# A change to a kernel

A Trainium2 kernel in raw Bass. Each change is traced through the code before it is run; then its result is given, and at the end why.

## The inputs

From the reference program:

~~~python
D_MODEL = 1024
BATCH = 1
SEQ = 128
DEPTH = 2
DEC_BATCH = 1
DEC_SEQ = 1024
PAST_LEN = 128
GRID_W = 64
N_HEADS = 8
N_KV_HEADS = 2
HEAD_DIM = 64
ATTN_WIDTH = N_HEADS * HEAD_DIM
KV_WIDTH = N_KV_HEADS * HEAD_DIM
POOL_WIDTH = D_MODEL - ATTN_WIDTH
POOL_WINDOWS = (2, 4, 8, 16)
N_POOL_GROUPS = len(POOL_WINDOWS)
POOL_GROUP = POOL_WIDTH // N_POOL_GROUPS
FOURIER_WIDTH = D_MODEL // 4
N_FOURIER_GROUPS = 4
FOURIER_GROUP = FOURIER_WIDTH // N_FOURIER_GROUPS
CONV_WIDTH = D_MODEL - FOURIER_WIDTH
CONV_K = 3
D_FF = 2816
FFN_CONV_K = 3
ROPE_THETA = 10000.0
Q_BLOCK = 128
LN_EPS = 1e-6
RMS_EPS = 1e-6
N_EVEN = (DEPTH + 1) // 2
N_ODD = DEPTH // 2
N_ATTN_LAYERS = N_EVEN
IN_EVEN = ATTN_WIDTH + 2 * KV_WIDTH + POOL_WIDTH
IN_ODD = 3 * CONV_WIDTH + FOURIER_WIDTH
DEEPNORM_ALPHA = (2 * DEPTH) ** 0.25
DEEPNORM_BETA = (8 * DEPTH) ** -0.25
kernel_name = 'hybrid_diffusion_prefix_trunk_step'
_drawn_inputs = setup_inputs
def setup_inputs(seed: int = 0) -> dict:
    key = jax.random.key(seed)
    ks = iter(jax.random.split(key, 32))
    def nrm(shape, scale):
        return jax.random.normal(next(ks), shape, jnp.float32) * scale
    D = D_MODEL
    return {
        'x_prompt': nrm((BATCH, SEQ, D), 1.0),
        'x_sample': nrm((DEC_BATCH, DEC_SEQ, D), 1.0),
        'cache_k': nrm((DEC_BATCH, N_ATTN_LAYERS, PAST_LEN, N_KV_HEADS, HEAD_DIM), 1.0),
        'cache_v': nrm((DEC_BATCH, N_ATTN_LAYERS, PAST_LEN, N_KV_HEADS, HEAD_DIM), 1.0),
        'c': nrm((DEC_BATCH, D), 1.0),
        'c_ctx': nrm((D,), 1.0),
        'w_ada': nrm((DEPTH, D, 6 * D), D ** -0.5),
        'b_ada': nrm((DEPTH, 6 * D), 0.02),
        'w_in_even': nrm((N_EVEN, D, IN_EVEN), D ** -0.5),
        'q_norm_g': 1.0 + nrm((N_EVEN, HEAD_DIM), 0.02),
        'k_norm_g': 1.0 + nrm((N_EVEN, HEAD_DIM), 0.02),
        'w_pool': nrm((N_EVEN, N_POOL_GROUPS, POOL_GROUP, POOL_GROUP), POOL_GROUP ** -0.5),
        'pool_scale': 1.0 + nrm((N_EVEN, POOL_WIDTH), 0.02),
        'w_in_odd': nrm((N_ODD, D, IN_ODD), D ** -0.5),
        'conv_w': nrm((N_ODD, CONV_K, CONV_WIDTH), CONV_K ** -0.5),
        'conv_b': nrm((N_ODD, CONV_WIDTH), 0.02),
        'w_out': nrm((DEPTH, D, D), D ** -0.5 * DEEPNORM_BETA),
        'w_up': nrm((DEPTH, D, 2 * D_FF), D ** -0.5),
        'ffn_conv_w': nrm((DEPTH, FFN_CONV_K, D_FF), FFN_CONV_K ** -0.5),
        'ffn_conv_b': nrm((DEPTH, D_FF), 0.02),
        'w_down': nrm((DEPTH, D_FF, D), D_FF ** -0.5 * DEEPNORM_BETA),
        'ln_g': 1.0 + nrm((DEPTH, 2, D), 0.02),
        'ln_b': nrm((DEPTH, 2, D), 0.02),
    }
def setup_inputs(seed=0):
    import zlib
    import numpy as np
    out = dict(_drawn_inputs(seed))
    spreads = {}
    factors = {'cache_k': 8.0,
     'cache_v': 8.0,
     'q_norm_g': 8.0,
     'pool_scale': 25.532,
     'conv_b': 8.0,
     'ffn_conv_b': 8.0}
    for name, (base, spread) in spreads.items():
        noise = np.random.default_rng([zlib.crc32(name.encode()), seed]).standard_normal(out[name].shape)
        drawn = base * np.exp(spread * noise) if base else spread * noise
        out[name] = __import__('jax').numpy.asarray(drawn.astype(out[name].dtype))
    for name, factor in factors.items():
        out[name] = (out[name] * factor).astype(out[name].dtype)
    return out
~~~

## The kernel

This version passes the check below. Parts that the changes do not touch are left out, as marked.

~~~python
from contextlib import ExitStack
import numpy as np
import concourse.bass as bass
from concourse import mybir
F32 = mybir.dt.float32
F32R = mybir.dt.float32r
ALU = mybir.AluOpType
ACT = mybir.ActivationFunctionType
AX_X = mybir.AxisListType.X
P = 128
D = 1024
KD = D // P
CTX, LAT, PAST = 128, 1024, 128
TOK = CTX + LAT
NT = TOK // P
# ... lines 16 to 18 left out
HD, NH, NKV = 64, 8, 2
G = NH // NKV
AW = NH * HD
# ... lines 22 to 36 left out
PPW = TOK + 24
# ... lines 38 to 43 left out
D_QKV = 0
# ... lines 45 to 57 left out
QL = LAT // 4
QUARTERS = (0, 2, 1, 3)
POS_BANKS = (3, 4, 5, 7)
ADA_SLOTS = 6
CHUNKS = (0, 1, 3, 4)
# ... lines 63 to 75 stand in the diff
ADA_ALL = 24
LATE_CHUNKS = {(m // 3, m % 3): ADA_LATE - 1 + m for m in range(1, 12)}
LATE_SLOTS = 6
QUADS = 4
ADA_ROWS = 2 * QUADS
def constants():
    con = np.zeros((P, NCON), np.float32)
    con[:, C_ID:C_ID + P] = np.eye(P)
    for g, w in enumerate(WINDOWS):
        for j in range(8):
            con[:, C_EDGE + 16 * g + j] = w / (min(j + w // 2, CTX) - max(j - w // 2, 0))
            t = CTX - 8 + j
            con[:, C_EDGE + 16 * g + 8 + j] = w / (min(t + w // 2, CTX) - max(t - w // 2, 0))
# ... lines 89 to 110 left out
    cc, cs = table(CTX)
# ... lines 112 to 117 left out
def build(nc, t):
    ctx = ExitStack()
    with ctx:
        base = (nc.sbuf_base + 31) // 32 * 32
# ... lines 122 to 124 left out
        def at(name, shape, dt, off):
            return nc.alloc_sbuf_tensor_at(name, shape, dt, offset=off)
# ... lines 127 to 136 left out
        act_a = at("act_a", [P, KD, 2, TOK], F32R, off_a)
        act_b = at("act_b", [P, KD, 2, TOK], F32R, off_b)
        con = fixed("con", [P, NCON])
        cols = fixed("cols", [P, 2, 4, KD, 2])
# ... lines 141 to 143 left out
        stats = fixed("stats", [P, 4, 48])
        small = fixed("small", [P, 64])
        off_raw_u = end[0]
        raw_u = fixed("raw_u", [P, 2, KD, P])
        raw_d = fixed("raw_d", [P, 2, D])
        off_uw = end[0]
        uw = fixed("uw", [P, 2, 2, KD, P], F32R)
        off_s = end[0]
        dw = at("dw", [P, 2, 2, D], F32R, off_s)
        ident = con[:, C_ID:C_ID + P]
        eps = con[:, C_EPS:C_EPS + 1]
        ln_y = at("ln_y", [P, 3, D], F32, off_s)
        ln_z = at("ln_z", [P, D], F32, off_s + 16384)
        ln_u = at("ln_u", [P, D], F32, off_s + 20480)
        ln_g = [at(f"ln_g{i}", [P, D], F32, off_s + 24576 + 4096 * i) for i in range(2)]
# ... lines 159 to 165 stand in the diff
        prow = at("prow", [P, 4, P], F32, off_a)
        kt = at("kt", [P, NKV, NKEY], F32R, off_s)
        vv = at("vv", [P, NKEY // P, 2, 3, HD], F32R, off_s + 10240)
        off_q = off_s + 25600
# ... lines 170 to 221 left out
        ps = ctx.enter_context(nc.psum_tensor("ps", [P, 8, 512], F32))
# ... lines 223 to 234 left out
        ada_used, ada_bank = sem("ada_used"), sem("ada_bank")
        ada_st = [sem(f"ada_st{i}") for i in range(3)]
        brow = [sem(f"brow{i}") for i in range(2)]
        brow_mm, cols_done = sem("brow_mm"), sem("cols_done")
        x_ld = [sem(f"x_ld{i}") for i in range(3)]
# ... lines 240 to 243 left out
        stat1, sd1, rs1, norm1, x1_rdy = (sem(x) for x in ("stat1", "sd1", "rs1", "norm1", "x1_rdy"))
        stat2, sd2, rs2, z_rdy = (sem(x) for x in ("stat2", "sd2", "rs2", "z_rdy"))
        zt_done, mod_done, act_hi, act_rdy = (sem(x) for x in ("zt_done", "mod_done", "act_hi", "act_rdy"))
# ... lines 247 to 275 left out
        def dram_rows(ap, tile):
            return ap[bass.ds(tile * P, P), :]
        def u_source(n, f=None):
            if f is not None:
                l, gate = n
                w, col = t["w_up"][l], gate * DFF + f * P
            elif n < U_FFN0:
                w, col = t["w_in_even"][0], QK + NKV * HD + n * P
            elif n < U_CONV:
                w, col = t["w_in_odd"][0], 3 * CW + (n - U_FOUR) * P
            return w.rearrange("(k p) n -> p k n", p=P)[:, :, bass.ds(col, P)]
        LN = {"in": dict(ph=0, i1=None, i4=0, im=None), "mid0": dict(ph=1, i1=0, i4=1, im=0), "mid1": dict(ph=2, i1=2, i4=3, im=1)}
# ... lines 288 to 295 left out
        class Step:
            def __init__(self, base, i=None):
                self.base, self.i = base, i
            def tile(self, lag):
                return self.base - lag if self.i is None else self.i * 3 + (self.base - lag)
            def third(self, lag):
                return (self.base - lag) // 3 if self.i is None else self.i + (self.base - lag) // 3
            def slot(self, lag):
                return (self.base - lag) % 3
            def live(self, lag):
                return self.i is not None or 0 <= self.base - lag < NT
            def first(self, lag):
                return self.i is None and self.base == lag
        def ln_steps(eng, step, loop=lambda i: None):
            for s in range(3):
                step(Step(s))
            with eng.Fori(0, 2) as i:
                loop(i)
                for s in range(3, 6):
                    step(Step(s, i))
            loop(None)
            for s in range(9, 11):
                step(Step(s))
        class Group:
# ... lines 320 to 331 left out
            def turn(self, t):
# ... lines 333 to 348 left out
        def _(sp):
# ... lines 350 to 352 left out
            def d_unit(n, src, width=D):
                sp.wait_ge(d_split, n + 1)
                sp.dma_start(raw_d[:, n % 2, 0:width], src).then_inc(d_loaded[n % 2], 16)
            def ada_units(m, i=None):
                l, half = ada_half(m)
                col = half * 512 if i is None else i * 1536 + half * 512
                w = t["w_ada"][l].rearrange("(u kk p) n -> u p kk n", kk=2, p=P)
                for u in range(4):
                    a = 4 * m + u
                    sp.wait_ge(ada_used, a + 1 if i is None else i * 12 + (a + 1))
                    sp.dma_start(ada_w[:, a % ADA_SLOTS, :, :], w[u][:, :, bass.ds(col, 512)]).then_inc(ada_ld[a % ADA_SLOTS], 16)
            def late_units(m):
                l, half = ada_half(m)
                w = t["w_ada"][l].rearrange("(u kk p) n -> u p kk n", kk=2, p=P)
                for u in range(4):
                    a = 4 * (m - ADA_LATE) + u
# ... lines 369 to 375 stand in the diff
                sp.wait_ge(act_rdy, 3 * NT if stored == ADA_ALL else NT)
                for n in ns:
                    l, j = n // 4, CHUNKS[n % 4]
                    sp.wait_ge(brow_mm, n - 1)
                    sp.dma_start(bias_row[n % 2][0:ADA_ROWS, :], ada[l, :, j * D:(j + 1) * D]).then_inc(brow[n % 2], 16)
                    sp.dma_start(bias_row[n % 2][ADA_ROWS:ADA_ROWS + 1, :], t["b_ada"][l:l + 1, j * D:(j + 1) * D]).then_inc(brow[n % 2], 16)
# ... lines 382 to 395 stand in the diff
                    sp.dma_start(rows[ADA_ROWS:ADA_ROWS + 1, :], t["b_ada"][l:l + 1, j * D:(j + 1) * D]).then_inc(gate_ld, 16)
            def first_rows(src):
                for s in range(3):
                    sp.dma_start(ln_y[:, s, :], dram_rows(src, s)).then_inc(x_ld[s], 16)
            def mid_gains(l):
                sp.dma_start(gb_mid[l][:, 0, :], t["ln_g"][l, 0, :].partition_broadcast(P)).then_inc(gb_ld, 16)
                sp.dma_start(gb_mid[l][:, 1, :], t["ln_b"][l, 0, :].partition_broadcast(P)).then_inc(gb_ld, 16)
            def ln_loads(kind, src, dst=None):
# ... lines 404 to 427 stand in the diff
                    for j in range(3):
                        sp.wait_ge(x_st[j], 48 * (i1 + 1))
            def acc_loads(l):
                sp.wait_ge(out_done, NT * (l + 1))
                for j in range(3):
                    sp.dma_start(acc[l][:, 3 * j:3 * j + 3, :], xs[2 * l][3 * j * P:3 * (j + 1) * P, :].rearrange("(a p) n -> p a n", p=P)).then_inc(acc_ld, 16)
            def end_rows(l):
                sp.wait_ge(d_gated, 4 * NG * (l + 1))
                for c, row in enumerate((t["ln_g"], t["ln_b"])):
                    sp.dma_start(gb_end[:, c, :], row[l, 1, :].partition_broadcast(P)).then_inc(gb_ld, 16)
# ... lines 438 to 450 stand in the diff
                sp.dma_start(raw_d[:, n % 2, 0:4 * NKV * HD].rearrange("p (a n) -> p a n", a=2), t["w_in_even"][0].rearrange("(k a p) n -> k p a n", a=2, p=P)
                             [k][:, :, AW:QK + NKV * HD]).then_inc(d_loaded[n % 2], 16)
            late_units(13)
            bias_rows(range(2, 4), ADA_LATE)
            wq_unit(2)
            wq_unit(3)
            for m in (14, 15, 16):
                late_units(m)
            wq_unit(4)
            wq_unit(5)
            late_units(17)
            late_units(18)
            bias_rows(range(4, 6), ADA_LATE + 1)
# ... lines 464 to 591 left out
        def _(gp):
# ... lines 593 to 597 left out
            def chain(ins):
                chained[0] += 1
                ins.then_inc(g_step, 1)
                gp.wait_ge(g_step, chained[0])
            for m in range(ADA_TOP, ADA_ALL):
# ... lines 603 to 609 stand in the diff
                    gp.dma_start(ada[l, c::2, half * 512:half * 512 + 512], rows[c::32, :]).then_inc(done, 16)
            gp.wait_ge(bank_free[0], 3 + 6)
            gp.wait_ge(bank_free[1], 3 + 6)
            gp.wait_ge(brow_mm, 6)
# ... lines 614 to 616 left out
            for g, w in enumerate(WINDOWS):
                bufs, i, width, first, last = (pool_t1, pool_t2), 0, 2, 1, PPW
                chain(gp.tensor_tensor(bufs[0][:, 1:PPW], pp[:, g, 0:PPW - 1], pp[:, g, 1:PPW], ALU.add))
                while width < w:
                    h = width // 2
                    cur, nxt = bufs[i % 2], bufs[(i + 1) % 2]
                    first, last = first + h, last - h
# ... lines 624 to 664 left out
            def ln_affine(kind):
                i1 = LN[kind]["i1"]
# ... lines 667 to 681 left out
            def end_affine(l):
                gp.wait_ge(gb_ld, 32 * (2 * l + 2))
                for tile in range(NT):
                    n = NT * (2 * l + 1) + tile
                    y, st = acc[l][:, tile, :], stats[:, tile % 4, :]
# ... lines 687 to 697 left out
            gp.wait_ge(x1_rdy, NT)
            clear_pads(f_a[0], out_done, NT)
            end_affine(0)
            gp.wait_ge(brow_mm, 8)
            clear_pads(c_p, act_rdy, 3 * NT)
            ln_affine("mid1")
            gp.wait_ge(x1_rdy, 3 * NT)
# ... lines 705 to 707 left out
        def _(act):
            def copy(o, i):
                return act.activation(o, i, ACT.Copy)
            act.dma_start(con[:], host["k_con"]).then_inc(s_con, 16)
# ... lines 712 to 718 left out
            copy(par[:], ps[:, 0, 0:236]).then_inc(setup_c, 1)
            act.wait_ge(c_zero, 1)
            act.activation(conds[:, 0:2 * KD].rearrange("p (k c) -> p c k", c=2), ps[:, 0, 204:220].rearrange("p (c k) -> p c k", c=2), ACT.Silu).then_inc(setup_c, 1)
            def d_hi_at(slot, count, dst, width=D):
                act.wait_ge(d_loaded[slot], count * 16)
                copy(dst, raw_d[:, slot, 0:width]).then_inc(d_hi, 1)
            def top_evac(m):
                act.wait_ge(ada_used, ADA_SLOTS + 4 * m + 4)
                copy(ada_top[:, m, :], ps[:, 3 + m % 3, :]).then_inc(ada_bank, 1)
            def late_evac(m):
                e = m - ADA_LATE
                act.wait_ge(ada_used, ADA_SLOTS + 4 * m + 4)
                if e >= 2:
                    act.wait_ge(late_st[e % 2], 32 * (e // 2))
                copy(late_row[e % 2][:], ps[:, 6 + m % 2, :]).then_inc(ada_bank, 1)
            def u_hi_at(n, half, slot):
# ... lines 735 to 744 stand in the diff
                c0 = 0 if kind == "in" else 2
                def gate(k):
                    l = i1 // 2
                    act.wait_ge(gate_mm, 4 * l + k)
                    if l == 0 and k == 3:
                        act.wait_ge(mix_lo, NPG)
                    elif l == 1 and k == 1:
                        act.wait_ge(cm_lo, 3 * CB)
                    row = (ln_g[0], ln_g[1], g_end[1], g_end[0])[k - 1]
                    copy(row[:].rearrange("p (a n) -> p a n", a=2), ps[:, 6:8, :]).then_inc(gate_rdy, 1)
                def step(s):
                    if i4 is not None and s.live(2):
                        tile = s.tile(2)
                        cc = 1 if s.first(2) else 0
                        if s.first(2):
                            act.wait_ge(cols_done, {"in": 2, "mid0": 4, "mid1": 8}[kind])
                        act.wait_ge(zt_done, tile + (NT * i4 + 1))
                        if not s.first(2):
                            act.wait_ge(act_rdy, tile + NT * i4)
# ... lines 764 to 766 left out
                        o.then_inc(mod_done, 1)
                    if i1 is not None and s.live(0):
                        st = stats[:, s.slot(0), :]
                        act.wait_ge(stat1, s.tile(0) + (NT * i1 + 1))
                        act.activation(st[:, 14:15], st[:, 13:14], ACT.Sqrt, bias=eps, scale=1.0).then_inc(sd1, 1)
                        act.wait_ge(rs1, s.tile(0) + (NT * i1 + 1))
                        y = ln_y[:, s.slot(0), :]
                        act.activation(y, y, ACT.Identity, bias=st[:, 16:17], scale=st[:, 15:16]).then_inc(norm1, 1)
                    if i4 is not None and s.live(1):
                        st = stats[:, s.slot(1), :]
                        act.wait_ge(stat2, s.tile(1) + (NT * i4 + 1))
                        act.activation(st[:, 34:35], st[:, 33:34], ACT.Sqrt, bias=eps, scale=1.0).then_inc(sd2, 1)
                    def rounding():
                        if i4 is not None and s.live(2):
# ... lines 781 to 788 stand in the diff
                        if not s.first(1):
# ... lines 790 to 808 stand in the diff
                for k in (2 * n, 2 * n + 1):
                    d_hi_at(k % 2, k // 2 + 1, wq[:, k, 0, :], AW)
                if n == NPG - 1:
                    wkv_hi(0)
                    wkv_hi(1)
                for c in range(NCH):
                    act.wait_ge(up_done, 6 + 3 * n + c + 1)
                    for u0, ln, p0 in PPIECES[c]:
                        o = copy(pp[:, n, p0:p0 + ln], ps[:, 3 * (n % 2) + c, u0 - c * CH:u0 - c * CH + ln])
# ... lines 818 to 824 left out
            def k_round(src):
                copy(k4[:, :, 0, :].bitcast(F32R), src).then_inc(k_hi, 1)
            def kt_evac(idx, kb, bank):
                act.wait_ge(kt_tr, idx + 1)
                copy(kt[:, :, bass.ds(kb * P, P)], ps[:, 4 + bank, 0:256].rearrange("p (v t) -> p v t", v=2)).then_inc(kt_ev, 1)
            def qkv_tile(tile, par2, ctx_tile):
# ... lines 831 to 836 left out
                if ctx_tile:
                    copy(kv_out[:, 1, :], ps[:, vb, P:2 * P]).then_inc(v_out, 1)
                kb = LKB if ctx_tile else tile - 1
                copy(v_half(kb, 0), heads(ps[:, vb, P:2 * P])).then_inc(v_hi, 1)
                act.wait_ge(ss_done, tile + 1)
                act.activation(small[:, 32:42], small[:, 20:30], ACT.Sqrt, bias=eps, scale=1.0 / HD).then_inc(qsd, 1)
# ... lines 843 to 894 left out
            def mix_out(m):
                g, c = divmod(m, NCH)
                act.wait_ge(mix_done, m + 1)
                act.activation(mixed[g][:, c * CH:(c + 1) * CH], ps[:, MIX_BANKS[m % 3], 0:CH], ACT.Identity,
                               bias=0.0, scale=par[:, 200 + g:201 + g]).then_inc(mix_ev, 1)
# ... lines 900 to 1002 left out
            def end_root1(l, tile):
                st = stats[:, tile % 4, :]
# ... lines 1005 to 1010 left out
            def end_root2(tile):
                st = stats[:, tile % 4, :]
                act.wait_ge(stat2, 2 * NT + tile + 1)
                act.activation(st[:, 34:35], st[:, 33:34], ACT.Sqrt, bias=eps, scale=1.0).then_inc(sd2, 1)
            def end_norm2(tile):
                st = stats[:, tile % 4, :]
# ... lines 1017 to 1107 left out
            copy(ps[:, 0:2, :], gb_end[:, 1, :].rearrange("p (a n) -> p a n", a=2)).then_inc(b_row, 1)
# ... lines 1109 to 1111 left out
        def _(v):
            class Chain:
                def __init__(self):
                    self.n, self.i, self.per, self.start = 0, None, 0, 0
                def __call__(self, ins):
                    self.n += 1
                    ins.then_inc(v_step, 1)
                    v.wait_ge(v_step, self.n if self.i is None else self.i * self.per + self.n)
                def enter(self, i, per):
                    self.i, self.per, self.start = i, per, self.n
                def leave(self, passes):
                    assert self.n - self.start == self.per, (self.n - self.start, self.per)
                    self.n, self.i = self.start + passes * self.per, None
            chain = Chain()
            def lo(dst, src, hi):
                return v.tensor_tensor(dst, src, hi.bitcast(F32), ALU.subtract)
            def heads(ap):
                return ap.rearrange("p (h d) -> p h d", d=HD)
            def d_lo_at(n, slot, dst, hi, width=D, g=None):
                v.wait_ge(d_hi, n + 1 if g is None else g * 2 + (n + 1))
                lo(dst, raw_d[:, slot, 0:width], hi).then_inc(d_split, 1)
            def u_lo_at(n, half, slot):
                v.wait_ge(u_hi, n + 1)
                lo(uw[:, slot, 1, :, :], raw_u[:, slot, :, :], uw[:, slot, 0, :, :]).then_inc(u_split, 1)
            def cols_of(ns):
                for n in ns:
                    l, j = n // 4, n % 4
                    v.wait_ge(brow_mm, n + 1)
                    if n < 2:
                        v.wait_ge(setup_c, 1)
                        v.scalar_tensor_tensor(cols[:, 0, n, :, :], ps[:, 6 + n, 0:2 * KD].rearrange("p (k c) -> p k c", c=2), float(n),
                                               par[:, 220 + KD * n:220 + KD * (n + 1)].unsqueeze(2).broadcast_to([P, KD, 2]),
                                               ALU.add, ALU.add).then_inc(cols_done, 1)
# ... lines 1145 to 1153 stand in the diff
                chain(r)
                v.tensor_reduce(st[:, o + 17:o + 18], st[:, o:o + 2], AX_X, ALU.max)
                return v.bn_aggr(st[:, o + 12:o + 14], st[:, o:o + 12])
            def norm_scale(st, o):
# ... lines 1158 to 1168 stand in the diff
                    if i1 is not None and s.live(0):
                        tile, slot = s.tile(0), s.slot(0)
                        y, st = ln_y[:, slot, :], stats[:, slot, :]
                        if im is not None:
                            v.wait_ge(out_done, tile + (NT * im + 1))
                        if s.first(0):
                            v.wait_ge(gate_rdy, 2 * i1 + 1)
                        if s.i is None and s.base == 1:
                            v.wait_ge(gate_rdy, 2 * i1 + 2)
                        o, x = src(tile, slot)
                        gain = ln_g[0 if s.first(0) else 1]
                        chain(v.tensor_tensor(x, x, gain[:].rearrange("p (a n) -> p a n", a=o), ALU.mult))
                        v.wait_ge(x_ld[slot], s.third(0) * 16 + (48 * ph_ + 16))
                        rows = y.rearrange("p (a n) -> p a n", a=o)
                        v.scalar_tensor_tensor(rows, rows, ALPHA, x, ALU.mult, ALU.add).then_inc(out_evac, 1)
                        v.wait_ge(out_evac, tile + (NT * im + 1))
                        norm_stats(y, st, 0).then_inc(stat1, 1)
                        v.wait_ge(sd1, tile + (NT * i1 + 1))
# ... lines 1187 to 1196 stand in the diff
                    if i4 is not None and s.live(2):
# ... lines 1198 to 1205 stand in the diff
                    else:
                        chain.enter(i, 3 * ((3 if i1 is not None else 0) + (2 if i4 is not None else 0)))
# ... lines 1208 to 1214 stand in the diff
                for k in (2 * n, 2 * n + 1):
                    d_lo_at(D_QKV + k, k % 2, wq[:, k, 1, :], wq[:, k, 0, :], AW)
                if n == 1:
                    cols_of(range(2, 4))
            for k in range(KD // 2):
                n = D_QKV + KD + k
                v.wait_ge(d_hi, n + 1)
                lo(wkv[:, 2 * k:2 * k + 2, 1, :], raw_d[:, n % 2, 0:512].rearrange("p (a n) -> p a n", a=2), wkv[:, 2 * k:2 * k + 2, 0, :]).then_inc(d_split, 1)
            cols_of(range(4, 6))
            v.wait_ge(g_ld, 32)
            chain(v.tensor_scalar(g_row[:, 0, :], g_row[:, 0, :], HD ** -0.5, None, ALU.mult))
            def k_lo_of(idx, src):
                v.wait_ge(k_hi, idx + 1)
                lo(k4[:, :, 1, :].bitcast(F32R), src, k4[:, :, 0, :]).then_inc(k_lo, 1)
            def gains(kind, n):
                return g_row[:, kind, :].unsqueeze(1).broadcast_to([P, n, HD])
            def qkv_tile(tile, par2, ctx_tile, half=None):
# ... lines 1232 to 1240 left out
                lo(v_half(kb, 1), heads(ps[:, vb, P:2 * P]), v_half(kb, 0)).then_inc(qkv_free, 1)
# ... lines 1242 to 1468 left out
            def fold(b):
                first, second = f_raw[:, b, 0:LAT // 2], f_raw[:, b, LAT // 2:LAT]
# ... lines 1471 to 1554 left out
        def _(pe):
            PASSES = ((0, 0), (0, 1), (1, 0))
            pe.wait_ge(s_con, 16 * 11)
            for o, rows, i in ((0, 88, 0), (88, 88, 1), (176, 28, 2), (204, 32, 3)):
                pe.transpose(ps[:, 0, o:o + rows], prow[0:rows, i, :], ident[0:rows, 0:rows]).then_inc(setup_t, 1)
            def ada_block(m):
                pe.wait_ge(ada_bank, m + 1)
                for u in range(0, 4, 2):
                    for a in (4 * m + u, 4 * m + u + 1):
                        pe.wait_ge(ada_ld[a % ADA_SLOTS], 16 * (a // ADA_SLOTS + 1))
                    for q in range(QUADS):
                        a, kk = 4 * m + u + q // 2, q % 2
                        mm = pe.matmul(ps[32 * q:32 * q + 32, 3 + m % 3, :], conds[:, 2 * (2 * u + q):2 * (2 * u + q) + 32], ada_w[:, a % ADA_SLOTS, kk, :],
                                       start=u == 0, stop=u == 2)
                    mm.then_inc(ada_used, 2)
            def late_block(m):
                pe.wait_ge(ada_bank, m + 2)
                if m < ADA_LATE + 2:
                    pe.wait_ge(mod_done, NT)
                elif m >= 18:
                    pe.wait_ge(cols_done, 4)
                for u in range(0, 4, 2):
                    for a in (4 * (m - ADA_LATE) + u, 4 * (m - ADA_LATE) + u + 1):
                        pe.wait_ge(late_ld[a % LATE_SLOTS], 16 * (a // LATE_SLOTS + 1))
                    for q in range(QUADS):
                        a = 4 * (m - ADA_LATE) + u + q // 2
# ... lines 1581 to 1594 stand in the diff
                    pe.wait_ge(cols_done, n - 1)
                    for k in range(KD):
                        mm = pe.matmul(ps[:, 6 + n % 2, 2 * k:2 * k + 2], bias_row[n % 2][0:ADA_ROWS + 1, k * P:(k + 1) * P], con[0:ADA_ROWS + 1, C_SELC:C_SELC + 2],
# ... lines 1598 to 1617 stand in the diff
                    pe.wait_ge(gate_ld, 64 * (l + 1))
                    if l == 0:
                        pe.wait_ge(o_mul, NGR)
                else:
                    pe.wait_ge(gate_rdy, 4 * l + k - 1)
                gate(k % 2, ln_u if k <= 2 else ln_z)
            def ln_mid(l, kind, src, d0, u0):
                i4 = LN[kind]["i4"]
                gate_after = {2: 1, 4: 2, 5: 3, 6: 4} if l == 0 else {-1: 1, 4: 2, 5: 3, 6: 4}
                def ready(k):
                    if k in OUT_RAW:
                        pe.wait_ge(d_split, d0 + OUT_RAW.index(k) + 3)
                    else:
                        pe.wait_ge(out_lo, 4 * l + OUT_EXTRA.index(k) + 1)
                    if l == 0 and k >= 4:
                        pe.wait_ge(mix_lo, KD - k)
# ... lines 1634 to 1664 left out
                def first_chunk(gate_unit, c):
                    pe.wait_ge(act_rdy, NT * (2 * l + 1) + 3 * (c + 1))
# ... lines 1667 to 1676 left out
                for tile in range(7, NT):
                    project(tile, lambda: ln_turn(tile - 3, i4))
                first_chunk(0, 0)
                ln_turn(6, i4)
                first_chunk(1, 0)
                first_chunk(0, 1)
                ln_turn(7, i4)
                first_chunk(1, 1)
                ln_turn(8, i4)
                first_chunk(0, 2)
                first_chunk(1, 2)
            def chunk(out, u_slot, src, c):
                for k in range(KD):
                    for w, a in PASSES:
# ... lines 1691 to 1706 stand in the diff
                if c == 0:
                    pe.wait_ge(u_split, n + 3)
                if (n, c) == (1, 0):
# ... lines 1710 to 1716 stand in the diff
                    pool_chunk(n, c)
                    if (n, c) in LATE_CHUNKS:
                        late_block(LATE_CHUNKS[n, c])
                if n in (1, 3):
                    pe.wait_ge(ada_bank, 3 + (18 if n == 1 else ADA_ALL))
# ... lines 1722 to 1725 left out
            def qkv(tile):
# ... lines 1727 to 1729 left out
                for k in range(KD):
                    for a, w in PASSES:
                        x = act_a[:, k, a, tile * P:(tile + 1) * P]
                        st, sp_ = (k, a, w) == (0, 0, 0), (k, a, w) == (KD - 1, 1, 0)
# ... lines 1734 to 2006 left out
~~~

## The check

Each version is built for the chip and then run in the instruction-level simulator with its race detector on. The run must end, and the outputs must be finite and agree with the reference within bounds. A version can fail by a data race, a semaphore race, a deadlock, NaN or inf, wrong values, a read of memory that it has not written, or a refusal by the build. The simulator fills memory that was never written with NaN and refuses most reads of bytes that still belong to an earlier tile.

## Change 1, to the kernel above

~~~diff
--- before.py
+++ after.py
@@ -63,13 +63,13 @@
 def ada_half(m):
     if m < 4:
         return 0, m
-    if m < 7:
-        return 1, m - 4
-    if m < 13:
-        return 0, m - 3
-    return (1, 3) if m == 13 else (0, m - 4) if m < 16 else (1, m - 12)
+    if m == 4:
+        return 1, 0
+    if m < 11:
+        return 0, m - 1
+    return (1, m - 10) if m < 14 else (0, m - 4) if m < 16 else (1, m - 12)
 def ada_steps(kind):
-    return {s: [4 + s] for s in range(9)} if kind == "in" else {}
+    return {s: [s + 2] for s in range(2, 11)} if kind == "in" else {}
 C_ID, C_EDGE, C_SELC, C_SELB, C_EPS, C_FOLD, NCON = 0, 128, 192, 194, 450, 451, 453
 ADA_TOP = 4
 ADA_LATE = 13
@@ -159,7 +159,8 @@
         ada_w = at("ada_w", [P, ADA_SLOTS, 2, 512], F32, off_b)
         late_w = [at(f"late_w{i}", [P, 2, 512], F32, off_b + 55680 + 4096 * i if i < 4 else off_s + 4096 * (i - 3)) for i in range(LATE_SLOTS)]
         late_row = [at(f"late_row{i}", [P, 512], F32, off_s + 2048 * i) for i in range(2)]
-        ada_row = at("ada_row", [P, 3, 512], F32, off_s + 28672)
+        ada_row = at("ada_row", [P, 6, 512], F32, off_s + 24576)
+        ada_side = at("ada_side", [P, 3, 512], F32, off_s + 12288)
         bias_row = [at(f"bias_row{i}", [P, D], F32, off_s + 20480 + 4096 * i) for i in range(2)]
         ada_top = at("ada_top", [P, ADA_TOP, 512], F32, off_b + 24576)
         ada = nc.dram_tensor("ada_parts", (2, ADA_ROWS, 6 * D), F32, kind="Internal").ap()
@@ -369,7 +370,7 @@
                     if a >= LATE_SLOTS:
                         sp.wait_ge(ada_used, ADA_SLOTS + 4 * ADA_LATE + a - LATE_SLOTS + 1)
                     elif a == 4:
-                        sp.wait_ge(z_rdy, NT)
+                        sp.wait_ge(zt_done, NT)
                     sp.dma_start(late_w[a % LATE_SLOTS][:], w[u][:, :, half * 512:half * 512 + 512]).then_inc(late_ld[a % LATE_SLOTS], 16)
             def bias_rows(ns, stored):
                 ada_stored(sp, stored)
@@ -382,14 +383,18 @@
             def u_unit(n, src):
                 sp.wait_ge(u_split, n + 1)
                 sp.dma_start(raw_u[:, n % 2, :, :], src).then_inc(u_loaded[n % 2], 16)
-            for m in range(3):
-                ada_units(m)
+            def first_x(s):
+                sp.dma_start(ln_y[:, s, :], dram_rows(t["x_all"], s)).then_inc(x_ld[s], 16)
+            ada_units(0)
+            ada_units(1)
+            first_x(0)
+            ada_units(2)
+            ada_units(3)
+            first_x(1)
+            first_x(2)
+            ada_units(4)
             for n in range(2):
                 u_unit(n, u_source(n))
-            ada_units(3)
-            for s in range(3):
-                sp.dma_start(ln_y[:, s, :], dram_rows(t["x_all"], s)).then_inc(x_ld[s], 16)
-            ada_units(4)
             def gate_rows(l):
                 for rows, j in ((ln_u, 2), (ln_z, 5)):
                     sp.dma_start(rows[0:ADA_ROWS, :], ada[l, :, j * D:(j + 1) * D]).then_inc(gate_ld, 16)
@@ -404,24 +409,21 @@
                 i1, i4 = LN[kind]["i1"], LN[kind]["i4"]
                 def load(tile, slot):
                     sp.dma_start(ln_y[:, slot, :], dram_rows(src, tile)).then_inc(x_ld[slot], 16)
-                for s in range(1, 3):
-                    for m in ada_steps(kind).get(s, []):
-                        ada_units(m)
                 def step(tile, slot, used):
                     if i1 is not None:
                         sp.wait_ge(x1_rdy, tile + (NT * i1 + 1))
                         sp.dma_start(dram_rows(dst, tile), ln_y[:, slot, :]).then_inc(x_st[slot], 16)
                     if used is not None:
                         if i4 is not None:
-                            sp.wait_ge(z_rdy, tile + (NT * i4 + 1))
+                            sp.wait_ge(zt_done if i1 is None else z_rdy, tile + (NT * i4 + 1))
                         if i1 is not None:
                             sp.wait_ge(x_st[slot], used * 16 + 48 * i1)
                         load(tile + 3, slot)
                 with sp.Fori(0, 2) as i:
                     for j in range(3):
                         step(i * 3 + j, j, i + 1)
-                        for m in ada_steps(kind).get(3 + j, []):
-                            ada_units(m, i)
+                        if i1 is None:
+                            ada_units(5 + j, i)
                 for j in range(3):
                     step(6 + j, j, None)
                 if i1 is not None:
@@ -438,13 +440,15 @@
             def end_store(l, tile, dst):
                 sp.wait_ge(x1_rdy, NT * (2 * l + 1) + tile + 1)
                 sp.dma_start(dram_rows(dst, tile), acc[l][:, tile, :]).then_inc(x_st[tile % 3], 16)
-            for n in range(2, 4):
-                u_unit(n, u_source(n))
-            for k in range(2):
-                d_unit(D_QKV + k, t["w_in_even"][0][k * P:(k + 1) * P, 0:AW], AW)
             ln_loads("in", t["x_all"])
             def wq_unit(k):
                 d_unit(D_QKV + k, t["w_in_even"][0][k * P:(k + 1) * P, 0:AW], AW)
+            ada_units(11)
+            u_unit(2, u_source(2))
+            u_unit(3, u_source(3))
+            wq_unit(0)
+            wq_unit(1)
+            ada_units(12)
             def wkv_unit(k):
                 n = D_QKV + KD + k
                 sp.wait_ge(d_split, n + 1)
@@ -603,7 +607,8 @@
                 l, half = ada_half(m)
                 gp.wait_ge(ada_bank, m + 4)
                 if m < ADA_LATE:
-                    rows, done = ada_row[:, (m - ADA_TOP) % 3, :], ada_st[(m - ADA_TOP) % 3]
+                    rows = ada_side[:, (4, 11, 12).index(m), :] if m in (4, 11, 12) else ada_row[:, m - 5, :]
+                    done = ada_st[(m - ADA_TOP) % 3]
                 else:
                     rows, done = late_row[(m - ADA_LATE) % 2][:], late_st[(m - ADA_LATE) % 2]
                 for c in range(2):
@@ -735,10 +740,8 @@
                 act.wait_ge(u_loaded[slot], half * 16 + 16)
                 act.wait_ge(up_done, n * 3 + 3)
                 copy(uw[:, slot, 0, :, :], raw_u[:, slot, :, :]).then_inc(u_hi, 1)
-            for m in range(ADA_TOP):
+            for m in range(2):
                 top_evac(m)
-            for n in range(2):
-                u_hi_at(n, 0, n)
             def ln_act(kind, dest):
                 i1, i4 = LN[kind]["i1"], LN[kind]["i4"]
                 l = 0 if kind in ("in", "mid0") else 1
@@ -781,8 +784,7 @@
                             tile = s.tile(2)
                             act.wait_ge(mod_done, tile + (NT * i4 + 1))
                             copy(dest[:, :, 0, bass.ds(tile * P, P)], ln_u[:].rearrange("p (k t) -> p k t", k=KD)).then_inc(act_hi, 1)
-                    if i1 is not None:
-                        rounding()
+                    rounding()
                     if i4 is not None and s.live(1):
                         tile = s.tile(1)
                         act.wait_ge(rs2, tile + (NT * i4 + 1))
@@ -790,19 +792,46 @@
                             act.wait_ge(zt_done, tile + NT * i4)
                         st = stats[:, s.slot(1), :]
                         act.activation(ln_z[:], ln_y[:, s.slot(1), :], ACT.Identity, bias=st[:, 36:37], scale=st[:, 35:36]).then_inc(z_rdy, 1)
-                    if i1 is None:
-                        rounding()
-                if i1 is not None:
-                    for k in (1, 2, 3, 4):
-                        gate(k)
+                for k in (1, 2, 3, 4):
+                    gate(k)
                 ln_steps(act, step)
-            ln_act("in", act_a)
+            def first_norm(s):
+                if s.live(2):
+                    tile = s.tile(2)
+                    cc = 1 if s.first(2) else 0
+                    if s.first(2):
+                        act.wait_ge(cols_done, 2)
+                    act.wait_ge(zt_done, tile + 1)
+                    if not s.first(2):
+                        act.wait_ge(act_rdy, tile)
+                    for k in range(KD):
+                        o = act.activation(ln_u[:, k * P:(k + 1) * P], ps[:, 6 + k // 4, (k % 4) * P:(k % 4 + 1) * P],
+                                           ACT.Identity, bias=cols[:, 0, 0, k, cc:cc + 1], scale=cols[:, 0, 1, k, cc:cc + 1])
+                    o.then_inc(mod_done, 1)
+                st, y = stats[:, s.slot(0), :], ln_y[:, s.slot(0), :]
+                if s.live(0):
+                    act.wait_ge(stat2, s.tile(0) + 1)
+                    act.activation(st[:, 34:35], st[:, 33:34], ACT.Sqrt, bias=eps, scale=1.0).then_inc(sd2, 1)
+                if s.live(2):
+                    tile = s.tile(2)
+                    act.wait_ge(mod_done, tile + 1)
+                    copy(act_a[:, :, 0, bass.ds(tile * P, P)], ln_u[:].rearrange("p (k t) -> p k t", k=KD)).then_inc(act_hi, 1)
+                if s.live(0):
+                    act.wait_ge(rs2, s.tile(0) + 1)
+                    act.activation(y, y, ACT.Identity, bias=st[:, 36:37], scale=st[:, 35:36]).then_inc(z_rdy, 1)
+                if s.i is None and s.base == 0:
+                    top_evac(2)
+                    top_evac(3)
+                elif s.i is None and s.base == 1:
+                    for n in range(2):
+                        u_hi_at(n, 0, n)
+            ln_steps(act, first_norm)
             def wkv_hi(k):
                 n = D_QKV + KD + k
                 act.wait_ge(d_loaded[n % 2], 16 * (n // 2 + 1))
                 copy(wkv[:, 2 * k:2 * k + 2, 0, :], raw_d[:, n % 2, 0:512].rearrange("p (a n) -> p a n", a=2)).then_inc(d_hi, 1)
             act.wait_ge(pp_zero, 1)
-            act.wait_ge(ada_used, ADA_SLOTS + 4 * ADA_LATE)
+            act.wait_ge(ada_bank, 3 + ADA_LATE)
             for n in range(NPG):
                 if n in (1, 2):
                     u_hi_at(n + 1, (n + 1) // 2, (n + 1) % 2)
@@ -1145,9 +1174,6 @@
                         continue
                     v.tensor_scalar(cols[:, l, j, :, :].rearrange("p k c -> p (k c)"), ps[:, 6 + n % 2, 0:16],
                                     1.0 if j % 2 else 0.0, None, ALU.add).then_inc(cols_done, 1)
-            u_lo_at(0, 0, 0)
-            u_lo_at(1, 0, 1)
-            cols_of(range(2))
             def norm_stats(x, st, o):
                 for h in range(2):
                     r = v.bn_stats(st[:, o + 6 * h:o + 6 * h + 6], x[:, 512 * h:512 * (h + 1)])
@@ -1158,11 +1184,13 @@
                 chain(v.reciprocal(st[:, o + 15:o + 16], st[:, o + 14:o + 15]))
                 return v.tensor_scalar(st[:, o + 16:o + 17], st[:, o + 12:o + 13], st[:, o + 15:o + 16], -1.0, ALU.mult, ALU.mult)
             def ada_evac(m, i=None):
-                slot, turn, used = (m - ADA_TOP) % 3, (m - ADA_TOP) // 3, ADA_SLOTS + 4 * m + 4
+                used = ADA_SLOTS + 4 * m + 4
                 v.wait_ge(ada_used, used if i is None else i * 12 + used)
-                if turn:
-                    v.wait_ge(ada_st[slot], 32 * turn if i is None else i * 32 + 32 * turn)
-                v.tensor_copy(ada_row[:, slot, :], ps[:, 3 + m % 3, :]).then_inc(ada_bank, 1)
+                if i is not None:
+                    row = ada_row[:, bass.ds(i * 3 + (m - 5), 1), :].rearrange("p a n -> p (a n)")
+                else:
+                    row = ada_side[:, (4, 11, 12).index(m), :]
+                v.tensor_copy(row, ps[:, 3 + m % 3, :]).then_inc(ada_bank, 1)
             def ln_vec(kind, dest, src):
                 ph_, i1, i4, im = (LN[kind][x] for x in ("ph", "i1", "i4", "im"))
                 def step(s):
@@ -1187,10 +1215,7 @@
                         norm_scale(stats[:, slot, :], 0).then_inc(rs1, 1)
                     if i4 is not None and s.live(1):
                         tile, slot = s.tile(1), s.slot(1)
-                        if i1 is not None:
-                            v.wait_ge(x1_rdy, tile + (NT * i1 + 1))
-                        else:
-                            v.wait_ge(x_ld[slot], s.third(1) * 16 + (48 * ph_ + 16))
+                        v.wait_ge(x1_rdy, tile + (NT * i1 + 1))
                         norm_stats(ln_y[:, slot, :], stats[:, slot, :], 20).then_inc(stat2, 1)
                         v.wait_ge(sd2, tile + (NT * i4 + 1))
                         norm_scale(stats[:, slot, :], 20).then_inc(rs2, 1)
@@ -1198,8 +1223,6 @@
                         tile = s.tile(2)
                         v.wait_ge(act_hi, tile + (NT * i4 + 1))
                         lo(dest[:, :, 1, bass.ds(tile * P, P)], ln_u[:].rearrange("p (k t) -> p k t", k=KD), dest[:, :, 0, bass.ds(tile * P, P)]).then_inc(act_rdy, 1)
-                    for m in ada_steps(kind).get(s.base, []):
-                        ada_evac(m, s.i)
                 def loop(i):
                     if i is None:
                         chain.leave(2)
@@ -1208,7 +1231,30 @@
                 ln_steps(v, step, loop)
             def from_psum(tile, slot):
                 return 2, ps[:, 2 * slot:2 * slot + 2, :]
-            ln_vec("in", act_a, None)
+            def first_norm(s):
+                if s.live(0):
+                    tile, st = s.tile(0), stats[:, s.slot(0), :]
+                    v.wait_ge(x_ld[s.slot(0)], s.third(0) * 16 + 16)
+                    norm_stats(ln_y[:, s.slot(0), :], st, 20).then_inc(stat2, 1)
+                    v.wait_ge(sd2, tile + 1)
+                    norm_scale(st, 20).then_inc(rs2, 1)
+                for m in ada_steps("in").get(s.base, []):
+                    ada_evac(m, s.i)
+                if s.live(2):
+                    tile = s.tile(2)
+                    v.wait_ge(act_hi, tile + 1)
+                    lo(act_a[:, :, 1, bass.ds(tile * P, P)], ln_u[:].rearrange("p (k t) -> p k t", k=KD), act_a[:, :, 0, bass.ds(tile * P, P)]).then_inc(act_rdy, 1)
+                if s.i is None and s.base < 2:
+                    cols_of(range(s.base, s.base + 1))
+                    if s.base:
+                        u_lo_at(0, 0, 0)
+                        u_lo_at(1, 0, 1)
+            def first_loop(i):
+                if i is None:
+                    chain.leave(2)
+                else:
+                    chain.enter(i, 6)
+            ln_steps(v, first_norm, first_loop)
             for n in range(NPG):
                 if n in (1, 2):
                     u_lo_at(n + 1, (n + 1) // 2, (n + 1) % 2)
@@ -1581,14 +1627,12 @@
                         mm = pe.matmul(ps[32 * q:32 * q + 32, 6 + m % 2, :], conds[:, 2 * (2 * u + q):2 * (2 * u + q) + 32], late_w[a % LATE_SLOTS][:, q % 2, :],
                                        start=u == 0, stop=u == 2)
                     mm.then_inc(ada_used, 2)
-            def top_cols():
-                pe.wait_ge(ada_bank, 3 + ADA_TOP)
-                for n in range(2):
-                    for k in range(KD):
-                        mm = pe.matmul(ps[:, 6 + n, 2 * k:2 * k + 2], ada_top[:, 2 * n + k // 4, (k % 4) * P:(k % 4 + 1) * P],
-                                       con[:, C_FOLD:C_FOLD + 2], start=True, stop=True)
-                    mm.then_inc(brow_mm, 1)
-                pe.wait_ge(cols_done, 2)
+            def top_cols(n):
+                pe.wait_ge(ada_bank, 3 + 2 * n + 2)
+                for k in range(KD):
+                    mm = pe.matmul(ps[:, 6 + n, 2 * k:2 * k + 2], ada_top[:, 2 * n + k // 4, (k % 4) * P:(k % 4 + 1) * P],
+                                   con[:, C_FOLD:C_FOLD + 2], start=True, stop=True)
+                mm.then_inc(brow_mm, 1)
             def cols_mm(ns):
                 for n in ns:
                     pe.wait_ge(brow[n % 2], 32 * (n // 2))
@@ -1598,20 +1642,23 @@
                                        start=True, stop=True)
                     mm.then_inc(brow_mm, 1)
             pe.wait_ge(setup_c, 2)
-            for m in range(ADA_TOP):
-                ada_block(m)
-            top_cols()
+            for n in range(2):
+                ada_block(2 * n)
+                ada_block(2 * n + 1)
+                top_cols(n)
+            pe.wait_ge(cols_done, 2)
             def gate(cond, rows):
                 for h in range(2):
                     mm = pe.matmul(ps[:, 6 + h, :], con[0:ADA_ROWS + 1, C_SELB + P * cond:C_SELB + P * (cond + 1)], rows[0:ADA_ROWS + 1, 512 * h:512 * (h + 1)],
                                    start=True, stop=True)
                 mm.then_inc(gate_mm, 1)
             def ln_turn(tile, i4):
+                z = ln_z if i4 else ln_y[:, tile % 3, :]
                 pe.wait_ge(z_rdy, NT * i4 + tile + 1)
                 if tile:
                     pe.wait_ge(mod_done, NT * i4 + tile)
                 for k in range(KD):
-                    mm = pe.transpose(ps[:, 6 + k // 4, (k % 4) * P:(k % 4 + 1) * P], ln_z[:, k * P:(k + 1) * P], ident)
+                    mm = pe.transpose(ps[:, 6 + k // 4, (k % 4) * P:(k % 4 + 1) * P], z[:, k * P:(k + 1) * P], ident)
                 mm.then_inc(zt_done, 1)
             def mid_gate(l, k):
                 if k == 1:
@@ -1691,16 +1738,13 @@
                         mm = pe.matmul(out, uw[:, u_slot, w, k, :], src[:, k, a, c * CH:(c + 1) * CH],
                                        start=(k, w, a) == (0, 0, 0), stop=(k, w, a) == (KD - 1, 1, 0))
                 mm.then_inc(up_done, 1)
-            def ln_turns(kind, next_chunk):
-                for s in range(NT + 1):
-                    for m in ada_steps(kind).get(s, []):
-                        ada_block(m)
-                    if s == 6:
+            def first_turns(next_chunk):
+                for tile in range(NT):
+                    if tile == 5:
                         next_chunk(0)
-                    if s:
-                        ln_turn(s - 1, LN[kind]["i4"])
-                    if s == NT:
-                        next_chunk(1)
+                    ln_turn(tile, 0)
+                    ada_block(ADA_TOP + tile)
+                next_chunk(1)
             def pool_chunk(n, c):
                 if n == 0:
                     pe.wait_ge(act_rdy, 3 * (c + 1))
@@ -1710,7 +1754,7 @@
                     pe.wait_ge(ada_bank, 3 + ADA_LATE)
                 pe.wait_ge(bank_free[n % 2], 3 * (n // 2) + c + 1)
                 chunk(ps[:, 3 * (n % 2) + c, 0:CH], n % 2, act_a, c)
-            ln_turns("in", lambda c: pool_chunk(0, c))
+            first_turns(lambda c: pool_chunk(0, c))
             late_block(LATE_CHUNKS[0, 1])
             for n in range(U_POOL, U_FFN0):
                 for c in range(0 if n else 2, NCH):
~~~

### Trace

1. Hunks in order.
   - `ada_half` and `ada_steps` are remapped.
   - `ada_row` grows to 6 rows at off_s+24576, and `ada_side` (3 rows) is added at off_s+12288.
   - `late_units` gates a==4 on `zt_done`.
   - SP prologue: `first_x` is interleaved with ada units.
   - `ln_loads` reloads on `zt_done` and issues `ada_units(5+j, i)`. Units 11 and 12 follow the loop, around u and wq units.
   - Pool picks its source row by m.
   - ACT gets `first_norm` (in-place y), moves `top_evac(2,3)` and `u_hi_at`, and waits on `ada_bank` before wq.
   - DVE gets a `first_norm`, a new `ada_evac` row and `chain.enter(i, 6)`.
   - PE gets `top_cols(n)`, a `ln_turn` reading `ln_y` when i4==0, and `first_turns`.

2. Does the remap cover every half once? m=0..3 gives (0,0..3), 4 gives (1,0), 5..10 give (0,4..9), 11..13 give (1,1..3), 14 and 15 give (0,10) and (0,11), and 16..23 give (1,4..11). Both layers receive 0..11. In the loop, `i * 1536 + half * 512` for m=5,6,7 gives halves 4,5,6, then 7,8,9 at i=1, matching m=8,9,10. `bias_rows(range(2,4), ADA_LATE)` needs layer 0 halves 6..9, which are m=7..10. `bias_rows(range(4,6), ADA_LATE+1)` needs layer 1 halves 0..3, which are m=4,11,12,13. Both are covered.

3. Row addresses relative to off_s. `ln_y` is 0..12288, `ada_side` 12288..18432, `ln_z` 16384..20480, `ln_u` and `bias_row[0]` 20480..24576, `ada_row` 24576..36864, and `bias_row[1]` 24576..28672. Does `ada_side[2]` (16384..18432) collide with `ln_z`? The first phase now normalises into `y`, and `ln_turn` takes `ln_y` when i4 is 0, so `ln_z` is idle until the gate rows. `bias_row[1]` lies over ada_row 0 and 1. Its load follows `ada_stored(sp, stored)`, whose body is left out. The old code needed the same drain before the mid phase, and the call sits directly ahead of the load. Bytes 34816..36864 are newly used. Neighbouring declarations are left out, so nothing printed shows a clash.

4. Without the ring wait, do early DMAs mix on `ada_st`? m=4,7,10 share `ada_st[0]`, two DMAs each, 96 in all. The Trainium skill's DMA page warns that a partial count is ambiguous when DMAs share a semaphore. The intermediate waits are exactly the ones removed from `ada_evac`. Rows are no longer reused: i=0 writes rows 0,1,2, i=1 writes 3,4,5, and side rows are 0,1,2 for m=4,11,12. A wait for the full 96 is unambiguous. Pool reads `ada_row[:, m - 5, :]`, the row DVE wrote, after `ada_bank` m+4.

5. `ada_bank` is incremented by ACT and DVE. Can m=4's evacuation overtake ACT's evacuation of m=3? `top_cols(1)` waits for `3 + 2*1 + 2` = 7, so all four ACT copies are complete before PE reaches block 4. DVE's evac 4 waits for `ada_used` 26, which is block 4. Pool's value 8 therefore implies evac 4, and the counts stay ordered.

6. Start-up deadlock test.
   - SP: `ada_units(1)` waits at most for `ada_used` 8, met by block 0's first half, then `first_x(0)` issues. PE block 0 follows `setup_c` 2, so setup is over before x lands.
   - ACT evacuates 0 and 1, then needs `stat2` 1. DVE supplies it after `x_ld[0]`=16, and `rs2` 1 follows.
   - DVE then waits for `brow_mm` 1, supplied by `top_cols(0)` at bank count 5. ACT moves on to evac 2 and 3 after blocks 2 and 3, whose loads precede `first_x(1)`.
   - DVE step 1 gets `sd2` 2 after ACT's evac 3, and `brow_mm` 2 then arrives. Its `u_lo_at(0)` needs ACT's `u_hi_at(0)`, whose load follows `ada_units(4)`. That needs `ada_used` 20, which is block 3's first half.
   - `cols_done` 2 is raised ahead of the u splits, and PE proceeds. No cycle appears.

7. Middle trips. PE turn t runs `ln_turn(t)`, then block 4+t. DVE step s evacuates m=s+2, needing PE turn s-2. That block needs evac s-1, done in DVE step s-3 from s=5 on, and by ACT's `top_evac(2)` and `top_evac(3)` at s=3 and 4. ACT step s modulates tile s-2 on `zt_done` s-1, again turn s-2, whose `mod_done` s-2 came from ACT step s-1. SP's units m are issued after `zt_done` m-4, from turn m-5, and block m runs in turn m-4. Their last slot wait needs block m-1's first half, turn m-5. At m=8 (i=1, j=0) the wait is 12+24=36 = 6+30, inside block 7. The load of tile 6 comes after units 7 and needs `zt_done` 4, while step 6 needs it later. All progress.

8. The last trips. At tile 5 `next_chunk(0)` needs `act_rdy` 3, set in DVE step 4, whose evac 6 used turn 2. Steps 9 and 10 evacuate 11 and 12 from blocks of turns 7 and 8. `ada_units(11)` precedes u units 2 and 3, which need only the u splits of step 1. wq 0 and 1 use the idle raw_d slots. `ada_units(12)` needs `ada_used` 52, half of block 11. The final `next_chunk(1)` needs `act_rdy` 6, from step 7. Nothing stalls.

9. In-place normalisation: `act.activation(y, y, ...)` follows `rs2`, which follows DVE's reads of y. PE transposes `ln_y[:, tile % 3, :]` after `z_rdy`. The reload of that slot waits for `zt_done` tile+1 from the last transpose, and matmuls complete in program order. `s.third(0) * 16 + 16` gives 16 for tiles 0..2, 32 at tile 3 and 48 at tile 6. A stats slot is rewritten only after that reload, hence after ACT's last use. The `ln_u` guard `act_rdy` tile remains.

10. Chain count: `norm_stats` chains once and `norm_scale` once, so three steps give 6, equal to `chain.enter(i, 6)`. `leave(2)` yields 6+12=18 and the assertion holds. Steps 9 and 10 have live(0) false.

11. PSUM: `top_cols(1)` writes bank 7 while DVE may read bank 6, which are different banks. `pe.wait_ge(cols_done, 2)` closes both before the transposes. ada banks 3..5 are reused only at `ada_bank` m+1. Chunk 0 uses bank 0, after setup.

12. `late_w[4]` and `late_w[5]` cover `ln_y` slots 1 and 2. Their load waits for `zt_done` 9, so the last readers are done. `late_row` covers slot 0 and is written after a late block that waited for `mod_done` 9. ACT's wq writes now wait for `ada_bank` 16, which is at least as strong as the old `ada_used` wait. The dynamic row view has one row of 512 fp32, a legal SBUF output for a DVE copy from PSUM.

13. Every traced suspicion closes. The riskiest new access is PE's read of `ln_y` against the reload, closed by `sp.wait_ge(zt_done if i1 is None else z_rdy, ...)`. Remaining doubt lies in the unprinted neighbours of `ada_row` and the body of `ada_stored`. The forecast is a pass.

Verdict before the run: it passes the check (chance of passing: 82 in 100).

### Result

The version passed the check. It also gave the right result on a Trainium2 chip.

## Why change 1 passed

A near version failed with a semaphore race:

~~~text
SemaphoreRace: Activation (I-1806) increments semaphore 123:ada_bank from 16 to 17 and is not ordered after Pool (I-1181)'s wait for it >= 16, which can be met by DVE (I-4092) (incremented it to 16) and also by this update: on hardware the wait may pass after either.
~~~

From that version to this one:

~~~diff
--- before.py
+++ after.py
@@ -832,5 +832,5 @@
                 copy(wkv[:, 2 * k:2 * k + 2, 0, :], raw_d[:, n % 2, 0:512].rearrange("p (a n) -> p a n", a=2)).then_inc(d_hi, 1)
             act.wait_ge(pp_zero, 1)
-            act.wait_ge(ada_used, ADA_SLOTS + 4 * ADA_LATE)
+            act.wait_ge(ada_bank, 3 + ADA_LATE)
             for n in range(NPG):
                 if n in (1, 2):
~~~

The easiest place to break is the hand-over of `ada_bank` from DVE to ACT at m=12. Pool's `gp.wait_ge(ada_bank, m + 4)` asks for 16 there, and DVE's `ada_evac(12)` makes the sixteenth increment. That evacuation stands in DVE's step 10. ACT's step 10 waits on other engines only for `zt_done` 9 and `act_rdy` 8, and `act_rdy` 8 comes from DVE's step 9. `late_block(13)` asks only for `ada_bank` 15, so PE can finish it before evacuation 12, and ACT's `late_evac(13)` could then increment first.

The near version waited for `ada_used` 6 + 52 = 58, which says that PE finished block 12, not that DVE copied it. The message names this: ACT's step from 16 to 17 is unordered after Pool's wait for 16, which either update can meet. Pool could store `ada_side` row 2 unwritten. `act.wait_ge(ada_bank, 3 + ADA_LATE)` places ACT's later increments after DVE's.

The old kernel was safe with the `ada_used` wait because DVE evacuated 12 in step 8, before the `rs2` 9 of step 9 that ACT awaited. The rule comes from the message: a wait must not be open to an increment of another engine that is ordered neither after the wait nor after the increments it counts.

The trace in hindsight. The deciding place is touched in step 12, which calls the new wait "at least as strong as the old `ada_used` wait" but does not see why the stronger wait is needed. Step 5 tests the ACT-to-DVE hand-over at m=4 and then says "the counts stay ordered"; the return hand-over from DVE to ACT, 16 to 17, is never tested. So the pass was reached without closing its main risk. Step 3 rested on the left-out body of `ada_stored` and on unprinted neighbours of `ada_row`, step 4 on the unprinted full-count wait; the run found no fault in either.

To carry over. When evacuations that increment a semaphore shared by two engines move to later steps, check at each hand-over that the next engine's first increment is ordered after the other's last, or after each wait that counts up to that last one. A wait on the producer's matmul count does not show that the copy was made.
